# A change to a kernel

A Trainium2 kernel in raw Bass. Each change is traced through the code before it is run; then its result is given, and at the end why.

## The inputs

From the reference program:

~~~python
D_MODEL = 1024
BATCH = 1
SEQ = 256
DEPTH = 2
N_A_LAYERS = max(1, DEPTH // 2)
N_B_LAYERS = DEPTH - N_A_LAYERS
D_RNN = 1536
N_RNN_BLOCKS = 16
RNN_BLOCK = D_RNN // N_RNN_BLOCKS
CONV_WIDTH = 4
RGLRU_C = 8.0
D_FF = -(-8 * D_MODEL // (3 * 256)) * 256
N_HEADS = 16
N_KV_GROUPS = 4
HEADS_PER_GROUP = N_HEADS // N_KV_GROUPS
D_QK = 96
D_V = 64
ROPE_DIMS = D_QK // 4
ROPE_THETA = 500000.0
CMP_BLOCK = 32
CMP_STRIDE = 16
CMP_HIDDEN = 256
SEL_BLOCK = 64
SEL_TOPK = 8
WINDOW = 512
Q_BLOCK = 128
N_BRANCH = 3
EPS = 1e-6
N_MIXERS = 2
N_A = (DEPTH + 1) // N_MIXERS
N_B = DEPTH // N_MIXERS
S5_WIDTH = D_MODEL
S5_GROUP = 16
S5_GROUPS = S5_WIDTH // S5_GROUP
S5_STATE = 64
S5_CHUNK = 128
S5_DT_MIN = 1e-3
S5_DT_MAX = 1e-1
N_HEADS_2 = 8
HEAD_DIM = D_MODEL // N_HEADS_2
ATTN_WIDTH = N_HEADS_2 * HEAD_DIM
MOBA_BLOCK = 256
MOBA_TOPK = 3
ROT_DIM = HEAD_DIM // 4
D_FF_2 = 2816
MACARON_WEIGHT = 0.5
_drawn_inputs = setup_inputs
def setup_inputs(seed=0):
    out = dict(first_inputs(seed))
    for name, value in second_inputs(seed + 1).items():
        if name != "x":
            out[name + "_2"] = value
    return out
def setup_inputs(seed=0):
    import zlib
    import numpy as np
    out = dict(_drawn_inputs(seed))
    spreads = {}
    factors = {'norm_g': 3.683,
     'a_conv_b': 3.6,
     'a_b_ra': 8.0,
     'a_b_ix': 8.0,
     'kv_norm_g': 8.0,
     'cmp_pos_k': 8.0,
     'cmp_pos_v': 3.093,
     'b_gate_bias': 8.0,
     'ffn_norm_2': 3.506,
     'mix_norm_2': 5.904,
     's5_a_re_2': 8.0,
     's5_b_re_2': 2.892,
     's5_b_im_2': 2.913,
     's5_c_re_2': 2.963,
     's5_c_im_2': 2.906,
     'moba_q_norm_2': 8.0,
     'moba_k_norm_2': 8.0}
    for name, (base, spread) in spreads.items():
        noise = np.random.default_rng([zlib.crc32(name.encode()), seed]).standard_normal(out[name].shape)
        drawn = base * np.exp(spread * noise) if base else spread * noise
        out[name] = __import__('jax').numpy.asarray(drawn.astype(out[name].dtype))
    for name, factor in factors.items():
        out[name] = (out[name] * factor).astype(out[name].dtype)
    return out
~~~

## The kernel

This version passes the check below. Parts that the changes do not touch are left out, as marked.

~~~python
from contextlib import ExitStack
import numpy as np
import concourse.bass as bass
import concourse.mybir as mybir
ALU = mybir.AluOpType
ACT = mybir.ActivationFunctionType
AX = mybir.AxisListType
F32 = mybir.dt.float32
F32R = mybir.dt.float32r
I32 = mybir.dt.int32
P = 128
T = 256
D = 1024
# ... lines 14 to 34 left out
NG = 4
CB = 32
CS = 16
NC = (T - CB) // CS + 1
# ... lines 39 to 76 left out
HALF = {"w8": 8 * P, "w22": 11 * P, "w12": 6 * P}
# ... lines 78 to 91 left out
UNITS = {
    "rglru": [("w8", 12), ("w12", 8)],
    "ffn": [("w8", 22), ("w22", 8)],
    "nsa": [("w8", 18)],
    "s5": [("w8", 12)],
    "moba": [("w8", 16)],
}
def number_phases(phases):
    units, at = [], {k: 0 for k in HALF}
# ... lines 101 to 120 left out
def two_blocks(nc, ins, out, phases):
    units = number_phases(phases)
    n_halves = 2 * len(units)
    with ExitStack() as ctx:
        def sem(name):
            return ctx.enter_context(nc.semaphore(name))
        base = (nc.sbuf_base + 31) // 32 * 32
        place = [base]
        def sb(name, shape, dt=F32, at=None):
            size = int(np.prod(shape[1:])) * 4
            size = (size + 31) // 32 * 32
            if at is None:
                at = place[0]
                place[0] += size
                assert place[0] <= nc.sbuf_usable_end, (name, place[0])
            return nc.alloc_sbuf_tensor_at(name, list(shape), dt, offset=at)
# ... lines 137 to 139 left out
            def sb(self, name, shape, dt=F32):
                size = (int(np.prod(shape[1:])) * 4 + 31) // 32 * 32
                t = sb(name, shape, dt, at=self.at)
                self.at += size
                assert self.at <= self.end, (name, self.at - self.end)
                return t
# ... lines 146 to 178 left out
        bank = [nc.alloc_psum_tensor(f"bank{b}", [P, 512], F32) for b in range(8)]
# ... lines 180 to 215 left out
        def half_size(half):
            return HALF[units[half // 2][0]]
# ... lines 218 to 226 left out
        WHOLE, LEFT, RIGHT = slice(0, P), slice(0, 64), slice(64, P)
# ... lines 228 to 265 left out
        early = Region(na.at, region[1])
        blk_k = early.sb("blk_k", [P, CB, NG * NC])
        blk_v = early.sb("blk_v", [P, CB // 2, NG * NC])
        vc_other = early.sb("vc_other", [P, 2, T])
        cmp_w = [early.sb(f"cmp_w{i}", [P, HALF["w8"]])[:, :] for i in range(5)]
        q_s = na.sb("q_s", [P, NH, T])
        qr_s = na.sb("qr_s", [P, NH, T])
        vc_s = na.sb("vc_s", [P, NG, 4, 64])
        na.at = max(na.at, early.at)
        early = Region(na.at, region[1])
        hid_t, gate_f = vc_other[:, 0, :], vc_other[0:48, 1, :]
        HID = (slice(0, NG * NC), slice(64, 64 + NG * NC))
        kc_raw = early.sb("kc_raw", [P, NG, T])
        vc_raw = early.sb("vc_raw", [P, 2, T])
        swap_s = [raw[i][:, UNIT_MAX - 2 * T:UNIT_MAX].rearrange("p (a t) -> p a t", a=2) for i in range(2)]
        turn_s = raw[2][:, UNIT_MAX - 2 * T:UNIT_MAX].rearrange("p (a t) -> p a t", a=2)
        prob = [na.sb(f"prob{i}", [P, 4, T]) for i in range(3)]
        cmp_w += [prob[i].rearrange("p a t -> p (a t)") for i in (2, 0, 1)]
        kk_s = na.sb("kk_s", [P, 2 * NG, T])
        v_sel = na.sb("v_sel", [P, 2, NG * 64])
        v_win = na.sb("v_win", [P, 2, NG * 64])
        na_tab = na.sb("na_tab", [P, NA_TAB])
        na_small = na.sb("na_small", [P, NA_SMALL])
        kc_s = na.sb("kc_s", [P, NG * 32])
        sc_rows = [[prob[2][:, i, :] for i in range(2)], [raw[i][:, HALF["w8"] * 2:HALF["w8"] * 2 + T] for i in range(2)]]
# ... lines 291 to 296 left out
        prob_c = late.sb("prob_c", [P, 2, NG, P])
        prob_t = [late.sb(f"prob_t{i}", [P, 2, 4, P]) for i in range(2)]
        hv_rep = prob_t[1]
# ... lines 300 to 305 left out
        v_s = mo.sb("v_s", [P, 2, D])
# ... lines 307 to 318 left out
        proj_read = sem("proj_read")
        pads_zero = sem("pads_zero")
        blk_made = sem("blk_made")
        cmp_gelu = sem("cmp_gelu")
# ... lines 323 to 331 left out
        cmp_late = sem("cmp_late")
        cmp_used = sem("cmp_used")
# ... lines 334 to 341 left out
        sc_read = sem("sc_read")
# ... lines 343 to 355 left out
        pv_done = sem("pv_done")
# ... lines 357 to 373 left out
        class Attention:
            def __init__(self, kind):
                self.nsa = kind == "nsa"
                self.branches = 2 if self.nsa else 1
                self.jobs = 8 if self.nsa else 4
                self.steps = self.jobs * self.branches
                self.step0, self.job0 = sub_n[kind], job_n[kind]
                self.prob = prob if self.nsa else mo_prob
                self.prob_t = prob_t if self.nsa else mo_prob_t
                tab = na_tab if self.nsa else mo_tab
                self.mask_in, self.mask, self.mask_ident = tab[:, 2 * T:3 * T + P], mask_s[:, 0:T], mask_s[:, T:T + P]
                self.ident = tab[:, 3 * T:3 * T + P]
                self.o_hi, self.o_lo = (hq_hi, hq_lo) if self.nsa else (mo_o_hi, mo_o_lo)
            def step(self, n):
                job, branch = divmod(n, self.branches)
                group, b = divmod(job, 2)
                return job, branch, group, b, P * (b + 1)
            def score_banks(self, n, keys):
                first = 2 * (n % 2)
                return [bank[first + a][:, :].rearrange("p (i k) -> p i k", k=keys) for a in range(keys // P)]
            def o_tile(self, group, b):
                tiles = slice(2 * group, 2 * group + 2) if self.nsa else slice(4 * group, 4 * group + 4)
                return tiles, slice(P * b, P * b + P)
# ... lines 397 to 401 left out
        def key_slot(branch, group):
            return 3 * branch + group if group < 3 else 6 + branch
        def query_slot(hd):
            group, i = divmod(hd, 4)
            return 3 * group + i if i < 3 else 12 + group
# ... lines 407 to 511 left out
        def _(sp):
# ... lines 513 to 531 left out
            def load_last_compression():
                for i in range(8, 12):
                    sp.wait_ge(cmp_used, i - 7)
                    sp.dma_start(cmp_w[i - 8], ins["cmp"][i]).then_inc(cmp_late, 16)
# ... lines 536 to 559 left out
        def _(pool):
# ... lines 561 to 655 left out
            class Turns:
# ... lines 657 to 681 left out
                def run(self, items):
                    base = self.n_turns
                    at = [None] * len(items)
                    for i, (src, _, ready) in enumerate(items):
                        pool.wait_ge(*ready)
                        at[i] = self.swap(src, (turned, base + i - 1) if base + i >= 2 else None)
# ... lines 688 to 690 left out
            def nsa_phase(ph):
                load_tables(ph)
                half0 = 2 * ph["u0"]
                base = proj_n["nsa"]
                def load_compression(i):
                    pool.wait_ge(half_used, half0 + i)
                    pool.dma_start(cmp_w[i], ins["cmp"][i]).then_inc(cmp_in[i // 4], 16)
                for i in range(3):
                    load_compression(i)
# ... lines 700 to 711 stand in the diff
                for i in range(6, 8):
                    pool.wait_ge(blk_made, 2 + 8 * (i - 6))
                    load_compression(i)
# ... lines 715 to 720 left out
                turns.run([(keys[0], keys[0], (proj_read, base + 4)), (keys[1], keys[1], (proj_read, base + 5)),
                           (keys[2], keys[2], (proj_read, base + 6)), (keys[3], keys[3], (joined[1], 48))])
                pool.wait_ge(cmp_used, 12)
                pool.memset(vc_s[:, :, :, :], 0.0).then_inc(pads_zero, 1)
# ... lines 725 to 730 left out
                def join_queries(i):
                    pool.wait_ge(proj_read, base + 13 + 3 * i)
# ... lines 733 to 735 left out
                def rotate_query(v, landed):
                    turns.rotate(query(v), qr_s[:, 2 * v:2 * v + 2, :], *landed)
# ... lines 738 to 741 left out
                swap_query(6, 4, (q_turned, 2))
                at3 = swap_query(3, 5, (q_turned, 3))
# ... lines 744 to 751 stand in the diff
            def moba_phase(ph):
                load_tables(ph)
# ... lines 754 to 825 left out
        def _(act):
# ... lines 827 to 909 left out
            def rglru_phase(ph):
# ... lines 911 to 941 left out
                def gelu_of_y(u):
                    act.wait_ge(y_scaled, u + 1)
                    y = y_gelu[:, 2 * u:2 * u + 2, :]
                    act.activation(y, y, ACT.Gelu_apprx_tanh).then_inc(y_made, 1)
# ... lines 946 to 974 left out
            def attention(att, at_step, behind_exps={}):
                def exps(n):
                    job, branch, group, b, keys = att.step(n)
                    act.wait_ge(negmax, att.step0 + n + 1)
                    if n >= 3:
                        act.wait_ge(prob_turned, att.step0 + n - 2)
                    p = att.prob[n % 3]
                    banks = att.score_banks(n, keys)
                    for i in range(4):
                        per = 4 // len(banks)
                        scale = 1.0 if att.nsa else qk_rstd[:, b, 4 * group + i:4 * group + i + 1]
                        act.activation(p[:, i, 0:keys], banks[i // per][:, i % per, :], ACT.Exp, bias=neg_s[n % 2][:, i:i + 1], scale=scale,
                                       accum_out=den_s[n % 2][:, i:i + 1]).then_inc(exp_made, 1)
                def keep(n):
                    job, branch, group, b, keys = att.step(n)
                    act.wait_ge(prob_turned, att.step0 + n + 1)
                    before = n // att.branches - (1 if att.branches == 2 else 2)
                    if before >= 0:
                        act.wait_ge(pv_done, att.job0 + before + 1)
                    for kt in range(b + 1):
                        act.activation(att.prob_t[n % 2][:, kt, :, :], bank[5 + kt][:, :].rearrange("p (i q) -> p i q", i=4),
                                       ACT.Copy).then_inc(prob_kept, 1)
                def hi_of_o(job):
                    group, b = divmod(job, 2)
                    tiles, tokens = att.o_tile(group, b)
                    width = 2 * P if att.nsa else 4 * P
                    act.wait_ge(pv_done, att.job0 + job + 1)
                    act.activation(att.o_hi[:, tiles, tokens], bank[(7, 4)[job % 2]][:, 0:width].rearrange("p (a q) -> p a q", q=P),
                                   ACT.Copy).then_inc(ohi_made, 1)
                for n in range(att.steps + 1):
                    if n < att.steps:
                        exps(n)
                    if n in behind_exps:
                        behind_exps[n]()
                    if n >= 1:
                        keep(n - 1)
                    if n in at_step:
                        at_step[n]()
                    if n >= 2 and (n - 1) % att.branches == att.branches - 1 and (n - 1) // att.branches >= 1:
                        hi_of_o((n - 1) // att.branches - 1)
                hi_of_o(att.jobs - 1)
            def nsa_phase(ph):
                half0 = 2 * ph["u0"]
                base = proj_n["nsa"]
                att = Attention("nsa")
                def copy_queries(u):
                    if u < 6:
                        act.wait_ge(proj_read, base + 11 + u)
                    else:
                        act.wait_ge(joined[2 + u - 6], 48)
                    act.activation(qr_s[0:96, 2 * u:2 * u + 2, :], q_s[0:96, 2 * u:2 * u + 2, :], ACT.Copy).then_inc(q_copied, 1)
# ... lines 1026 to 1029 left out
                def compressed_exps(part):
                    act.wait_ge(sc_ready, part + 1)
                    x = score_c[:, :, 8 * part:8 * part + 8, 0:NC]
                    act.activation(x, x, ACT.Exp).then_inc(sc_exp, 1)
                def compressed_probs(part):
# ... lines 1035 to 1040 stand in the diff
                        root(ph["norm"])
                        root_by_token("nsa")
                    if 2 <= j < 10:
                        act.activation(hq_hi[:, j - 2, :], h[:, j - 2, :], ACT.Copy, scale=gain("norm_10", j - 2)).then_inc(hqhi_made, 1)
# ... lines 1045 to 1072 stand in the diff
                att = Attention("moba")
                for j in range(22):
# ... lines 1075 to 1092 left out
                def last_weights():
                    for j in range(22, 24):
                        split_hi(half0 + j + SPLIT)
                attention(att, {}, {1: last_weights})
# ... lines 1097 to 1110 left out
            def s5_phase(ph):
# ... lines 1112 to 1119 left out
                def gelu(r):
                    act.wait_ge(ca_used, 2 * r + 2)
                    act.activation(u4_s[:, 2 * r:2 * r + 2, :, :], y_bank(r)[:, :].rearrange("p (k q c) -> p k q c", k=2, q=4),
                                   ACT.Gelu_apprx_tanh).then_inc(g_made, 1)
# ... lines 1124 to 1190 left out
        def _(dve):
# ... lines 1192 to 1222 left out
            def add_to_h(ph, m, psum):
                dve.scalar_tensor_tensor(h[:, m, :], psum[:, T:2 * T], ph["scale"], h[:, m, :], ALU.mult, ALU.add).then_inc(h_half, 1)
                halves_added[0] += 1
                dve.wait_ge(h_half, halves_added[0])
                dve.scalar_tensor_tensor(h[:, m, :], psum[:, 0:T], ph["scale"], h[:, m, :], ALU.mult, ALU.add)\
# ... lines 1228 to 1310 left out
            def ffn_phase(ph):
                half0 = 2 * ph["u0"]
                pairs0 = PAIRS * ph["f"]
                def pair(p, it=0):
# ... lines 1315 to 1337 left out
                    at = bass.ds(p * 2 * T + 4 * T * it, 2 * T) if p else slice(0, 2 * T)
# ... lines 1339 to 1360 left out
            def exp_tiny(out_ap, x, n):
# ... lines 1362 to 1375 left out
                own(dve.scalar_tensor_tensor(out_ap, p, 1.0, tiny_i[:, 0:n].bitcast(F32), ALU.add, ALU.mult))
# ... lines 1377 to 1495 left out
            def invert_by_token(kind):
# ... lines 1497 to 1503 stand in the diff
                    banks = att.score_banks(n, keys)
# ... lines 1505 to 1508 left out
                    else:
                        last = dve.scalar_tensor_tensor(neg_s[n % 2], max_s[n % 2], -1.0, qk_rstd[:, b, 4 * group:4 * group + 4], ALU.mult, ALU.mult)
                    last.then_inc(negmax, 1)
                def factor(n):
                    job, branch, group, b, keys = att.step(n)
# ... lines 1514 to 1516 left out
                    if att.nsa:
                        own(dve.reciprocal(den_s[n % 2], den_s[n % 2]))
                        g = gates_s[:, b, :].rearrange("p (h s) -> p h s", s=3)[:, 4 * group:4 * group + 4, 1 + branch]
# ... lines 1520 to 1522 left out
                    p = att.prob[n % 3][:, :, 0:keys]
                    dve.tensor_tensor(p, p, fac_s[n % 2][:, :, None].broadcast_to([P, 4, keys]), ALU.mult).then_inc(prob_made, 1)
                def lo_of_o(job):
                    group, b = divmod(job, 2)
                    tiles, tokens = att.o_tile(group, b)
                    width = 2 * P if att.nsa else 4 * P
                    dve.wait_ge(ohi_made, att.job0 + job + 1)
                    dve.tensor_tensor(att.o_lo[:, tiles, tokens], bank[(7, 4)[job % 2]][:, 0:width].rearrange("p (a q) -> p a q", q=P),
                                      att.o_hi[:, tiles, tokens].bitcast(F32), ALU.subtract).then_inc(o_made, 1)
                split_jobs = 0
# ... lines 1533 to 1538 stand in the diff
                        at_step[n]()
                    if n - 1 >= (split_jobs + 2) * att.branches:
                        lo_of_o(split_jobs)
                        split_jobs += 1
                for job in range(split_jobs, att.jobs):
                    lo_of_o(job)
            def nsa_phase(ph):
                half0 = 2 * ph["u0"]
                base = proj_n["nsa"]
# ... lines 1548 to 1556 left out
                def pairs_of_blocks():
                    for step in range(2):
                        rows = slice(64 * step, 64 * step + 64)
# ... lines 1560 to 1567 left out
                def keep_queries(u):
                    dve.wait_ge(half_used, half0 + 16 + 2 * u + 2)
                    dve.scalar_tensor_tensor(q_s[:, 2 * u:2 * u + 2, :], two(bank[NA_Q_BANKS[u]][:, :]), 96.0 ** -0.5,
                                             twice(rstd), ALU.mult, ALU.mult).then_inc(proj_read, 1)
# ... lines 1572 to 1579 left out
                def take(dst, psum, row):
                    return dve.tensor_tensor(dst, psum, row, ALU.mult)
                def masked_scores(part):
                    heads = slice(8 * part, 8 * part + 8)
                    turned_c = bank[(5, 4)[part]]
                    dve.wait_ge(sc_done, part + 1)
                    dve.wait_ge(pads_zero, 2)
                    for b in range(2):
                        for i in range(2):
                            dve.tensor_tensor(score_c[:, b, heads, 0:NC].rearrange("p (g e i) n -> p e g i n", g=2, e=2)[:, :, :, i, :],
                                              turned_c[:, P * (2 * b + i):P * (2 * b + i) + P].rearrange("p (e g n) -> p e g n", e=2, g=2)[:, :, :, 0:NC],
                                              na_tab[:, NA_CMASK + NC * b:NA_CMASK + NC * b + NC][:, None, None, :].broadcast_to([P, 2, 2, NC]),
                                              ALU.add).then_inc(sc_read, 1)
                def compressed_maxima(part):
                    heads = slice(8 * part, 8 * part + 8)
                    dve.wait_ge(sc_read, 4 * part + 4)
                    x, top = score_c[:, :, heads, 0:NC], cmp_max[:, :, heads]
                    own(dve.tensor_reduce(top, x, AX.X, ALU.max))
                    own(dve.tensor_scalar(top, top, -1e29, None, ALU.max))
                    dve.tensor_tensor(x, x, top[:, :, :, None].broadcast_to([P, 2, 8, NC]), ALU.subtract).then_inc(sc_ready, 1)
                def compressed_probs(part):
                    heads = slice(8 * part, 8 * part + 8)
                    x, den = score_c[:, :, heads, 0:NC], cmp_den[:, :, heads]
                    dve.wait_ge(sc_exp, part + 1)
                    own(dve.tensor_reduce(den, x, AX.X, ALU.add))
                    own(dve.tensor_scalar(den, den, 0.5, None, ALU.max))
                    own(dve.reciprocal(den, den))
                    dve.wait_ge(gates_made, 1)
                    g0 = gates_s[:, :, :].rearrange("p b (h s) -> p b h s", s=3)[:, :, heads, 0]
                    own(dve.tensor_tensor(den, den, g0, ALU.mult))
                    dve.tensor_tensor(x, x, den[:, :, :, None].broadcast_to([P, 2, 8, NC]), ALU.mult).then_inc(pc_made, 1)
# ... lines 1611 to 1616 stand in the diff
                        invert_by_token("nsa")
                    if 2 <= j < 10:
# ... lines 1619 to 1623 left out
                    if j == 1:
                        take(kc_raw[:, 0, :], bank[0][:, 0:T], rstd[:, :])
                        take(kc_raw[:, 1, :], bank[FIRST_BANK["nsa"]][:, T:2 * T], rstd[:, :]).then_inc(proj_read, 1)
                    if j == 2:
                        take(kc_raw[:, 2, :], bank[1][:, 0:T], rstd[:, :]).then_inc(proj_read, 1)
                    if j == 4:
                        take(vc_raw[:, :, :], two(bank[2][:, :]), twice(rstd)).then_inc(proj_read, 1)
                    if j in (6, 8, 10):
                        take(kk_s[:, j - 6:j - 4, :], two(bank[{6: 3, 8: 0, 10: 1}[j]][:, :]), twice(rstd)).then_inc(proj_read, 1)
                    if j in (12, 14):
                        dst, banks = (v_sel, v_win)[j // 2 - 6], NA_V_BANKS[j // 2 - 6]
                        for b in range(2):
                            dve.tensor_scalar(dst[:, b, :], bank[banks[b]][:, 0:T], rstd_tok[:, b:b + 1], None, ALU.mult)\
                               .then_inc(proj_read, 1)
                    if j == 7:
                        dve.wait_ge(tabs_in, 32)
                        dve.wait_ge(proj_read, base + 2)
                        dve.wait_ge(joined[0], 80)
                        blocks(blk_k, kc_raw, slice(0, P), 0, NG, na_small[:, 0:CB])
                    if j == 9:
                        dve.wait_ge(proj_read, base + 3)
# ... lines 1645 to 1653 left out
                    if j == 18:
                        dve.wait_ge(cmp_turned, 1)
                        dve.wait_ge(pads_zero, 1)
                        keys_t, values_t = (bank[5 + side][:, 0:2 * 64].rearrange("p (m n) -> p m n", m=2) for side in range(2))
# ... lines 1658 to 1665 left out
                    if j == 20:
# ... lines 1667 to 1671 left out
                        dve.wait_ge(pads_zero, 3)
                        for i in range(4):
# ... lines 1674 to 1696 stand in the diff
                def keep_values(u):
                    dve.wait_ge(half_used, half0 + 18 + 2 * u)
                    for b in range(2):
                        dve.tensor_scalar(v_s[:, b, T * u:T * u + T], bank[MO_V_BANKS[u][b]][:, 0:T], rstd_tok[:, b:b + 1],
                                          None, ALU.mult).then_inc(proj_read, 1)
# ... lines 1702 to 1729 left out
                def last_weights():
                    for j in range(22, 24):
                        split_lo(half0 + j + SPLIT)
                attention(Attention("moba"), {1: lambda: keep_values(3), 3: last_weights})
# ... lines 1734 to 1806 left out
            def s5_phase(ph):
# ... lines 1808 to 1818 left out
                def states(r):
                    tiles = slice(8 * r, 8 * r + 8)
# ... lines 1821 to 1902 left out
        def _(pe):
# ... lines 1904 to 1963 left out
            def ffn_phase(ph):
                half0 = 2 * ph["u0"]
                pairs0 = PAIRS * ph["f"]
                def pair(p, it=0):
                    half = half0 + 4 * p
                    for side in range(2):
                        psum = bank[2 * (p % 2) + side]
                        if p:
                            done = pairs0 + p - 1 + 2 * it
                            pe.wait_ge(up_scaled if side else gate_scaled, done)
                        if p == 0 and side == 0:
                            two_from_hg(half, [psum[:, 0:T], bank[FIRST_BANK["ffn"]][:, T:2 * T]], ph["hg"])
                        else:
                            for c in range(2):
                                from_hg(half + 2 * side + c, psum[:, c * T:(c + 1) * T], it)
                        if p == 0 and side == 0:
# ... lines 1980 to 2033 left out
            def rglru_phase(ph):
                half0 = 2 * ph["u0"]
                def gates(g):
# ... lines 2037 to 2042 left out
                    for side in range(2):
                        for i, rows in GATE_ORDER:
                            k, m = BD_TILES[i]
                            n = side * GT + m
                            psum = bank[5 + n // 2][rows, n % 2 * T:(n % 2 + 1) * T]
                            last = pe.matmul(psum, gate_w[:, (side * 4 + g) * 7 + i, rows], xc[:, slot + k, :],
                                             start=k == m, stop=(i, rows) not in GATE_OPEN)
                    last.then_inc(gates_done, 1)
                def project_recurrence(ph, half0):
                    def part(m, ks, used=0):
                        for k in ks:
                            hi, lo = weights(half0 + 2 * m + k // 6)
                            w = slice(k % 6 * P, k % 6 * P + P)
# ... lines 2056 to 2089 left out
            def token_major(half, side, psum):
                hi, lo = weights(half)
                for b in range(2):
                    t = slice(P * b, P * b + P)
                    for q in range(KT // 2):
                        k = side * (KT // 2) + q
                        w = slice(q * T, (q + 1) * T)
                        out_ap = psum[b][:, 0:T]
                        pe.matmul(out_ap, hg_hi[:, k, t], hi[:, w], start=k == 0, stop=False)
                        pe.matmul(out_ap, hg_lo[:, k, t], hi[:, w], start=False, stop=False)
                        last = pe.matmul(out_ap, hg_hi[:, k, t], lo[:, w], start=False, stop=k == KT - 1)
                last.then_inc(half_used, 1)
            def attention(att, score, pv, step_waits, after_scores, at_step):
                def scores(n):
                    job, branch, group, b, keys = att.step(n)
# ... lines 2105 to 2109 left out
                    for a, x in enumerate(banks):
                        pe.matmul(x, att.mask_ident, att.mask[:, T - keys:T][:, None, :].broadcast_to([P, per, keys]), start=True, stop=False)
                        for i in range(per):
                            q, k = score(branch, 4 * group + per * a + i, b)
                            last = pe.matmul(x[:, i, :], q, k[:, 0:keys], start=False, stop=i == per - 1)
                    last.then_inc(scores_done, 1)
                def turn(n):
                    job, branch, group, b, keys = att.step(n)
# ... lines 2118 to 2120 left out
                    for kt in range(b + 1):
                        for i in range(4):
                            last = pe.transpose(bank[5 + kt][:, P * i:P * i + P], att.prob[n % 3][:, i, P * kt:P * kt + P], att.ident)
                    last.then_inc(prob_turned, 1)
                def outputs(job):
                    group, b = divmod(job, 2)
                    pe.wait_ge(prob_kept, kept_at(att, (job + 1) * att.branches))
# ... lines 2128 to 2136 stand in the diff
                scores(1)
                if after_scores:
                    after_scores()
                for n in range(att.steps):
                    job = n // att.branches
                    if n + 2 < att.steps:
                        scores(n + 2)
                    if n in at_step:
                        at_step[n]()
                    if n % att.branches == 0 and job >= 1:
                        outputs(job - 1)
# ... lines 2148 to 2151 left out
            def nsa_phase(ph):
                half0 = 2 * ph["u0"]
                base = proj_n["nsa"]
                two_from_hg(half0, [bank[0][:, 0:T], bank[FIRST_BANK["nsa"]][:, T:2 * T]], ph["hg"])
                mean_square_by_token(ph["norm"])
                for j, b, c in ((2, 1, 0), (3, 2, 0), (4, 2, 1), (5, 3, 0), (6, 3, 1), (7, 0, 0), (8, 0, 1), (9, 1, 0), (10, 1, 1)):
                    if j in (7, 9):
                        pe.wait_ge(proj_read, base + 1 + (j == 9))
                    from_hg(half0 + j, bank[b][:, c * T:(c + 1) * T])
                for j in range(11, 15):
                    if j == 13:
                        pe.wait_ge(proj_read, base + 4)
                    token_major(half0 + j, (j - 11) % 2, [bank[i] for i in NA_V_BANKS[(j - 11) // 2]])
                pe.wait_ge(hq_made, KT)
                hi, lo = weights(half0 + 15)
                for k in range(KT):
# ... lines 2168 to 2174 stand in the diff
                    tok = 4 * i + q
                    slot = 2 * i if i < 4 else i - 4
                    return pe.matmul(bank[0][HID[0], 0:T], blk_k[0:96, tok, :], cmp_w[slot][0:96, T * q:T * q + T], start=tok == 0, stop=tok == CB - 1)
                def value_product(i, q):
                    pair = 4 * i + q
                    return pe.matmul(bank[1][HID[1], 0:T], blk_v[:, pair, :], cmp_w[2 * i + 1][:, T * q:T * q + T], start=pair == 0, stop=pair == CB // 2 - 1)
                for i in range(4):
                    pe.wait_ge(cmp_in[i // 2], 64)
                    for q in range(4):
                        keys = key_product(i, q)
                        values = value_product(i, q)
                    keys.then_inc(cmp_used, 1)
                    values.then_inc(cmp_used, 1)
                    if i == 1:
                        pe.wait_ge(logits_scaled, 1)
# ... lines 2190 to 2200 stand in the diff
                    pe.wait_ge(joined[2 + part], 48)
                    for e in range(2):
# ... lines 2203 to 2208 left out
                def compressed_turn(part):
                    pe.wait_ge(sc_rows_kept, 2 * part + 2)
                    for b in range(2):
                        for i in range(2):
                            last = pe.transpose(bank[(5, 4)[part]][:, P * (2 * b + i):P * (2 * b + i) + P], sc_rows[part][i][:, P * b:P * b + P],
                                                na_tab[:, 3 * T:3 * T + P])
                    last.then_inc(sc_done, 1)
                def compressed_probs(part):
                    pe.wait_ge(pc_made, part + 1)
                    if part:
                        pe.wait_ge(prob_kept, 12)
                    for b in range(2):
                        for a in range(2):
                            g = 2 * part + a
                            last = pe.transpose(bank[6][:, P * (2 * b + a):P * (2 * b + a) + P],
                                                score_c[:, b, 4 * g:4 * g + 4, :].rearrange("p h n -> p (h n)"), na_tab[:, 3 * T:3 * T + P])
# ... lines 2225 to 2230 stand in the diff
                    for k in range(KT):
# ... lines 2232 to 2243 stand in the diff
                            for m in range(2):
                                at = 64 * m
                                last = pe.transpose(bank[5 + side][:, at:at + NG * NC], hid_t[HID[side], P * m:P * m + P],
                                                    na_tab[HID[side], 3 * T + HID[side].start:3 * T + HID[side].stop])
# ... lines 2248 to 2257 left out
                                                 na_small[:, NA_W2V + 64 * m:NA_W2V + 64 * m + 64], start=m == 0, stop=m == 1)
                        last.then_inc(cmp_done, 1)
# ... lines 2260 to 2273 stand in the diff
                    pe.wait_ge(turned, turn_n["nsa"] + (4 if group < 2 else 8))
                    if n < 4:
# ... lines 2276 to 2294 stand in the diff
                half0 = 2 * ph["u0"]
# ... lines 2296 to 2311 left out
                att = Attention("moba")
                def values(u):
                    if u >= 2:
                        pe.wait_ge(proj_read, proj_n["moba"] + 2 * u)
# ... lines 2316 to 2333 left out
                key_scales()
# ... lines 2335 to 2346 stand in the diff
                    pe.wait_ge(mask_kept, 1 + ("nsa" in sub_n))
                def all_keys():
                    pe.wait_ge(k_scaled, 4)
                def all_values():
                    pe.wait_ge(proj_read, proj_n["moba"] + 8)
                attention(att, score, pv, step_waits, lambda: values(3), {0: all_keys, 1: all_values})
                project(ph, half0 + 24, 1, 8, mo_o,
                        lambda k: pe.wait_ge(o_made, job_n["moba"] + 2 * (k // 4) + 2))
            def s5_phase(ph):
                half0 = 2 * ph["u0"]
                def chunk_inputs(r):
# ... lines 2358 to 2360 left out
                    for kt in (2 * r, 2 * r + 1):
                        pe.wait_ge(ba_in[kt % 3], 16 * (kt // 3 + 1))
                        for q in range(4):
                            at = slice(CH * (4 * (kt % 2) + q), CH * (4 * (kt % 2) + q) + CH)
# ... lines 2365 to 2405 left out
                def gate_products(i, columns):
                    side, mp = divmod(i, 4)
                    hi, lo = weights(half0 + 8 + i)
                    for mm in columns:
                        m = 2 * mp + mm
                        if side == 0 and mm == columns[0]:
# ... lines 2412 to 2415 left out
                        for kk in range(4):
                            k = 4 * side + kk
                            if mp == 0 and mm == 0 and kk % 2 == 0:
                                pe.wait_ge(glo_made, k // 2 + 1)
                            w = slice((2 * kk + mm) * P, (2 * kk + mm + 1) * P)
# ... lines 2421 to 2477 left out
    kt = w.shape[0] // P
# ... lines 2479 to 2482 left out
def units_moving(w, cols):
    n = w.shape[1]
    return w.reshape(2, KT // 2, P, n // cols, cols).transpose(3, 2, 0, 1, 4).reshape(n // cols, P, KT * cols)
# ... lines 2486 to 2538 left out
def lay_out(i):
    gk, gv = NG * 96, NG * 64
    kv = i["kv_w"]
    k_cmp, v_cmp, k_sel, v_sel, k_win, v_win = np.split(kv, np.cumsum([gk, gv, gk, gv, gk]), axis=1)
# ... lines 2543 to 2618 left out
~~~

## The check

Each version is built for the chip and then run in the instruction-level simulator with its race detector on. The run must end, and the outputs must be finite and agree with the reference within bounds. A version can fail by a data race, a semaphore race, a deadlock, NaN or inf, wrong values, a read of memory that it has not written, or a refusal by the build. The simulator fills memory that was never written with NaN and refuses most reads of bytes that still belong to an earlier tile. The race detector takes semaphore waits and drains, with what follows from them, as order. Queue order serves between TensorE's matmuls and transposes, except in the row-tile case below; on another engine it does not order a compute instruction's write after an earlier compute instruction's read, whatever the distance. It also counts as data races, when nothing orders them, two engines on one PSUM bank and 32-partition quadrant, reads included; two matmuls from different row tiles of one tiling mode into one bank and quadrant; and two Pool instructions in which different Q7 cores both read or both write the same 16 partitions, the cores being counted from each operand's start partition. A wait on an engine's compute instruction covers its earlier compute instructions. Most reads of SBUF or PSUM bytes last written under another tensor's name are refused, padding included.

## Change 1, to the kernel above

~~~diff
--- before.py
+++ after.py
@@ -700,12 +700,11 @@
                 pool.wait_ge(proj_read, base + 2)
                 for p in range(3):
                     pool.dma_start(kc_raw[32 * p:32 * p + 32, 3, :], kc_raw[96:P, p, :]).then_inc(joined[0], 16)
-                for i in range(3, 5):
-                    load_compression(i)
                 pool.wait_ge(proj_read, base + 3)
                 for e in range(2):
                     pool.dma_start(vc_other[64 * e:64 * e + 64, :, :], vc_raw[64 - 64 * e:P - 64 * e, :, :]).then_inc(joined[0], 16)
-                load_compression(5)
+                for i in range(3, 6):
+                    load_compression(i)
                 pool.wait_ge(proj_read, base + 6)
                 for p in range(3):
                     pool.dma_start(kk_s[32 * p:32 * p + 32, 6:8, :], kk_s[96:P, p:p + 4:3, :]).then_inc(joined[1], 16)
@@ -744,8 +743,8 @@
                 at4 = swap_query(4, 6, (q_turned, 4))
                 rotate_query(3, at3)
                 join_queries(1)
+                rotate_query(4, at4)
                 at5 = swap_query(5, 7, (turned, turned0 + 5))
-                rotate_query(4, at4)
                 at7 = swap_query(7, 8, (turned, turned0 + 6))
                 rotate_query(5, at5)
                 rotate_query(7, at7)
@@ -1035,6 +1034,9 @@
                     act.wait_ge(pc_turned, part + 1)
                     act.activation(prob_c[:, :, 2 * part:2 * part + 2, :], bank[6][:, :].rearrange("p (b g q) -> p b g q", b=2, g=2),
                                    ACT.Copy).then_inc(pc_kept, 1)
+                def hidden(side):
+                    act.wait_ge(cmp_used, 12 - 4 * side)
+                    act.activation(hid_t[HID[side], :], bank[side][HID[side], 0:T], ACT.Gelu_apprx_tanh).then_inc(cmp_gelu, 1)
                 for j in range(26):
                     split_hi(half0 + j + SPLIT)
                     if j == 1:
@@ -1045,28 +1047,28 @@
                     if j == 13:
                         keep_mask(att, 2)
                     if j == 15:
-                        for side in (1, 0):
-                            act.wait_ge(cmp_used, 12 - 4 * side)
-                            act.activation(hid_t[HID[side], :], bank[side][HID[side], 0:T], ACT.Gelu_apprx_tanh).then_inc(cmp_gelu, 1)
+                        hidden(1)
                     if j == 18:
                         act.wait_ge(gate_lin, 2)
                         act.activation(gates_s[:, :, :], gates_s[:, :, :], ACT.Sigmoid).then_inc(gates_made, 1)
                     if j >= 16 and j % 2:
                         copy_queries((j - 16) // 2)
+                    if j == 17:
+                        hidden(0)
                     if j == 22:
                         copy_queries(6)
                     if j == 24:
                         rows_of_scores(0)
-                    if j == 25:
-                        compressed_exps(0)
                 def last_weights():
+                    compressed_exps(0)
                     for j in (26, 27):
                         split_hi(half0 + j + SPLIT)
+                    copy_queries(5)
                 def last_rows():
                     rows_of_scores(1)
                     copy_queries(7)
-                attention(att, {1: lambda: copy_queries(5), 2: last_rows, 7: lambda: compressed_exps(1), 9: lambda: compressed_probs(1)},
-                          {1: last_weights, 2: lambda: compressed_probs(0)})
+                attention(att, {7: lambda: compressed_exps(1)},
+                          {1: last_weights, 2: lambda: compressed_probs(0), 3: last_rows, 10: lambda: compressed_probs(1)})
                 project(ph, half0 + 28, 1)
             def moba_phase(ph):
                 half0 = 2 * ph["u0"]
@@ -1497,7 +1499,7 @@
                 dve.wait_ge(tok_rms_made, tok_n[kind] + 1)
                 dve.reciprocal(rstd_tok[:, :], rms_tok[:, :]).then_inc(tok_rstd_made, 1)
                 dve.wait_ge(tok_rstd_made, tok_n[kind] + 1)
-            def attention(att, at_step):
+            def attention(att, at_step, behind_maxima={}):
                 def maxima(n):
                     job, branch, group, b, keys = att.step(n)
                     dve.wait_ge(scores_done, att.step0 + n + 1)
@@ -1533,6 +1535,8 @@
                 for n in range(att.steps + 1):
                     if n < att.steps:
                         maxima(n)
+                    if n in behind_maxima:
+                        behind_maxima[n]()
                     if n >= 1:
                         factor(n - 1)
                     if n in at_step:
@@ -1611,6 +1615,8 @@
                 spills_done(dve, len(PREP_TILES[0]))
                 own(dve.memset(kc_raw[96:P, 3, :], 0.0))
                 for j in range(26):
+                    if j >= 16 and j % 2:
+                        keep_queries((j - 16) // 2)
                     split_lo(half0 + j + SPLIT)
                     if j == 1:
                         invert(ph["norm"])
@@ -1674,23 +1680,20 @@
                             rows = slice(32 * i, 32 * i + 32)
                             dve.tensor_copy(vc_s[rows, :, i, :], bank[6][rows, 0:NG * 64].rearrange("p (g v) -> p g v", g=NG))\
                                .then_inc(cmp_kept, 1)
-                    if j >= 16 and j % 2:
-                        keep_queries((j - 16) // 2)
                     if j in (19, 21, 23):
                         turn_queries((j - 19) // 2, (j - 19) // 2)
-                    if j == 24:
+                    if j == 25:
                         turn_queries(6, 3)
-                    if j == 25:
-                        masked_scores(0)
-                        compressed_maxima(0)
                 def last_weights():
                     for j in (26, 27):
                         split_lo(half0 + j + SPLIT)
                 def last_queries():
+                    compressed_maxima(0)
                     keep_queries(5)
                     compressed_probs(0)
-                attention(Attention("nsa"), {0: last_queries, 2: last_weights,
-                                             3: lambda: masked_scores(1), 6: lambda: compressed_maxima(1), 8: lambda: compressed_probs(1)})
+                attention(Attention("nsa"), {1: last_queries, 2: last_weights,
+                                             4: lambda: masked_scores(1), 6: lambda: compressed_maxima(1), 8: lambda: compressed_probs(1)},
+                          {1: lambda: masked_scores(0)})
                 project(ph, half0 + 28, 1)
             def moba_phase(ph):
                 half0 = 2 * ph["u0"]
@@ -2128,9 +2131,7 @@
                     if job >= 2:
                         pe.wait_ge(o_made, att.job0 + job - 1)
                     psum = bank[(7, 4)[job % 2]]
-                    for i in range(4):
-                        last = pv(psum, group, b, i)
-                    last.then_inc(pv_done, 1)
+                    pv(psum, group, b).then_inc(pv_done, 1)
                 def kept_at(att, n):
                     return kept0[0] + sum(att.step(x)[3] + 1 for x in range(n))
                 scores(0)
@@ -2168,7 +2169,7 @@
                     last = three_passes(bank[4][0:48, 0:T], hi[:, 48 * k:48 * k + 48], lo[:, 48 * k:48 * k + 48],
                                         hq_hi[:, k, :], hq_lo[:, k, :], k == 0, k == KT - 1)
                 last.then_inc(half_used, 1)
-                pe.wait_ge(proj_read, base + 10)
+                pe.wait_ge(proj_read, base + 6)
                 pe.wait_ge(tabs_in, 32)
                 pe.wait_ge(blk_made, 10)
                 def key_product(i, q):
@@ -2190,11 +2191,12 @@
                         for b in range(2):
                             last = pe.transpose(bank[4][:, T + 64 * b:T + 64 * b + 48], gate_f[:, P * b:P * b + P], na_tab[0:48, 3 * T:3 * T + 48])
                         last.then_inc(gate_turned, 1)
-                pe.wait_ge(cmp_late, 64)
-                for i in range(4, 8):
-                    for q in range(4):
-                        last = key_product(i, q)
-                    last.then_inc(cmp_used, 1)
+                def last_key_products():
+                    pe.wait_ge(cmp_late, 64)
+                    for i in range(4, 8):
+                        for q in range(4):
+                            last = key_product(i, q)
+                        last.then_inc(cmp_used, 1)
                 def compressed_rows(part):
                     pe.wait_ge(cmp_kept, 5)
                     pe.wait_ge(proj_read, base + 13 + 3 * part)
@@ -2225,6 +2227,8 @@
                     last.then_inc(pc_turned, 1)
                 def query_half(j):
                     u = (j - 16) // 2
+                    if j == 18:
+                        pe.wait_ge(proj_read, base + 10)
                     if j % 2 == 0 and u in NA_Q_FREED:
                         pe.wait_ge(proj_read, base + 11 + NA_Q_FREED[u])
                     hi, lo = weights(half0 + j)
@@ -2232,12 +2236,12 @@
                         last = three_passes(bank[NA_Q_BANKS[u]][:, j % 2 * T:(j % 2 + 1) * T], hi[:, P * k:P * k + P], lo[:, P * k:P * k + P],
                                             hq_hi[:, k, :], hq_lo[:, k, :], k == 0, k == KT - 1)
                     last.then_inc(half_used, 1)
-                for j in range(16, 26):
+                for j in range(16, 27):
                     query_half(j)
-                    if j == 23:
+                    if j == 17:
+                        last_key_products()
+                    if j == 24:
                         compressed_rows(0)
-                    if j == 24:
-                        compressed_turn(0)
                     if j == 18:
                         pe.wait_ge(cmp_gelu, 2)
                         for side in range(2):
@@ -2260,14 +2264,18 @@
                 att = Attention("nsa")
                 def score(branch, hd, b):
                     return qr_s[0:96, query_slot(hd), P * b:P * b + P], kk_s[0:96, key_slot(branch, hd // 4), :]
-                def pv(psum, group, b, i):
-                    out_ap = psum[64 * (i % 2):64 * (i % 2) + 64, P * (i // 2):P * (i // 2) + P]
-                    for branch in range(2):
-                        v = (v_sel, v_win)[branch]
-                        for kt in range(b + 1):
-                            pe.matmul(out_ap, v[:, kt, 64 * group:64 * group + 64], att.prob_t[branch][:, kt, i, :],
-                                      start=branch == 0 and kt == 0, stop=False)
-                    return pe.matmul(out_ap, vc_s[:, group, i, :], prob_c[:, b, group, :], start=False, stop=True)
+                def pv(psum, group, b):
+                    for i in (0, 2):
+                        cols = slice(64 * i, 64 * i + P)
+                        pe.matmul(psum[:, cols], vc_s[:, group, i:i + 2, :].rearrange("p i v -> p (i v)"), prob_c[:, b, group, :],
+                                  start=True, stop=False)
+                        for branch in range(2):
+                            v = (v_sel, v_win)[branch]
+                            for kt in range(b + 1):
+                                for e in range(2):
+                                    last = pe.matmul(psum[64 * e:64 * e + 64, cols], v[:, kt, 64 * group:64 * group + 64],
+                                                     att.prob_t[branch][:, kt, i + e, :], start=False, stop=branch == 1 and kt == b)
+                    return last
                 def step_waits(n):
                     group = att.step(n)[2]
                     pe.wait_ge(q_turned, 4)
@@ -2276,19 +2284,16 @@
                         pe.wait_ge(mask_kept, 1)
                         pe.wait_ge(proj_read, base + 13 + n)
                 def last_queries():
-                    query_half(26)
+                    compressed_turn(0)
                     query_half(27)
                 def kept_compressed(part):
                     pe.wait_ge(pc_kept, part + 1)
-                def rows_and_probs():
+                def rows_and_kept():
                     compressed_rows(1)
-                    compressed_probs(0)
-                def turned_and_kept():
-                    compressed_turn(1)
                     kept_compressed(0)
                 attention(att, score, pv, step_waits, last_queries,
-                          {1: rows_and_probs, 2: turned_and_kept,
-                           4: lambda: pe.wait_ge(sc_read, 8), 9: lambda: compressed_probs(1), 10: lambda: kept_compressed(1)})
+                          {0: lambda: pe.wait_ge(sc_read, 4), 1: lambda: compressed_probs(0),
+                           2: rows_and_kept, 3: lambda: compressed_turn(1), 4: lambda: pe.wait_ge(sc_read, 8), 9: lambda: compressed_probs(1), 10: lambda: kept_compressed(1)})
                 project(ph, half0 + 28, 1, 8, hq,
                         lambda k: pe.wait_ge(o_made, job_n["nsa"] + 2 * (k // 2) + 2))
             def moba_phase(ph):
@@ -2335,12 +2340,13 @@
                 values(2)
                 def score(branch, hd, b):
                     return qk_s[:, hd, P * b:P * b + P], qk_s[:, 8 + hd, :]
-                def pv(psum, group, b, i):
-                    hd = 4 * group + i
+                def pv(psum, group, b):
                     job = 2 * group + b
-                    for kt in range(b + 1):
-                        last = pe.matmul(psum[:, P * i:P * i + P], v_s[:, kt, P * hd:P * hd + P], att.prob_t[job % 2][:, kt, i, :],
-                                         start=kt == 0, stop=kt == b)
+                    for i in range(4):
+                        hd = 4 * group + i
+                        for kt in range(b + 1):
+                            last = pe.matmul(psum[:, P * i:P * i + P], v_s[:, kt, P * hd:P * hd + P], att.prob_t[job % 2][:, kt, i, :],
+                                             start=kt == 0, stop=kt == b)
                     return last
                 def step_waits(n):
                     pe.wait_ge(k_scaled, 2 * att.step(n)[2] + 2)
~~~

### Trace

1. Hunks in order.
- Pool: `load_compression(3)` and `(4)` move behind `proj_read` base+3 (`cmp_w[3..5]`, `cmp_in`). `rotate_query(4)` moves ahead of the swap of pair 5.
- ACT: `hidden(side)` is split out. Side 1 stays at j=15; side 0 goes to j=17, behind `copy_queries(0)`. `compressed_exps(0)`, `copy_queries(5)`, `last_rows` and `compressed_probs(1)` move to other attention steps.
- DVE: a `behind_maxima` hook is added. `keep_queries` moves ahead of `split_lo`, `turn_queries(6, 3)` to j=25, `masked_scores(0)` behind maxima 1, `last_queries` to step 1, `masked_scores(1)` to step 4.
- PE: `pv` takes whole jobs, and the nsa form starts with an M=128 matmul. The base+10 wait moves to j=18. The key products of i=4..7 move behind `query_half(17)`. `query_half(26)` joins the loop. `compressed_rows`/`compressed_turn` shift.

2. Pool loads. PE waits `cmp_in[i // 2]` at 64, which is four loads of 16, and `cmp_in[i // 4]` still gets four each. Base+3 comes from DVE at j=4, which needs none of these weights. The loads come later but complete.

3. Pool rotation. The swap of pair 5 waits `(turned, turned0 + 5)` and the swap of 7 waits `turned0 + 6`. With keys giving 4, pair 3 gives 5 and pair 4 gives 6, and both are now issued before the swap of 5. `rotate_query(4, at4)` needs the swap of 4, already issued. No cycle appears.

4. PE base+6 wait. Counting `proj_read`: j=1, 2, 4 give 1, 2, 3; j=6, 8, 10 give 4, 5, 6; the values give 7 to 10. Key and value products write banks 0 and 1, last read by DVE at counts 5 and 6. `token_major` at j=11 has no wait for 5 or 6, which suggests the value banks are others; `NA_V_BANKS` is left out.

5. Moved key products and memory. Which bytes do they read, and who may now write them? Regions: `early` starts at `na.at`, and `q_s = na.sb(...)` starts at the same address. Byte offsets from there:
- `blk_k`: 32*60*4 = 7680, so [0, 7680).
- `blk_v`: 16*60*4 = 3840, so [7680, 11520).
- `vc_other`: 2048, so [11520, 13568).
- `cmp_w[0]`: 4096, so [13568, 17664); `cmp_w[1]` [17664, 21760); `cmp_w[2]` [21760, 25856); `cmp_w[3]` [25856, 29952).
- `q_s`: NH is left out, but pairs 0 to 7 need 16 tiles, and 16*1024 = 16384 gives [0, 16384). `qr_s` is then [16384, 32768).

6. `q_s` against `blk_k`. `keep_queries(0)` waits `half_used` at half0+18, met by `query_half(17)`, which now precedes `last_key_products()`. It writes pair 0, [0, 2048), tokens 0 to 8 of 240 bytes each. The late products read tokens 16 to 31, [3840, 7680). Pair 1, [2048, 4096), touches token 16, but it waits for half 19, issued after the products on PE. This suspicion closes on the j=19 wait.

7. `qr_s` against `cmp_w`. ACT at j=17 runs `copy_queries(0)` first: `act.wait_ge(proj_read, base + 11 + u)`, u=0, then writes `qr_s[0:96, 0:2, :]`, bytes [16384, 18432). That covers the tail of `cmp_w[0]` (16384 to 17664) and the head of `cmp_w[1]` (17664 to 18432).
PE in `last_key_products` reads `cmp_w[slot][0:96, T * q:T * q + T]` with slot = i-4 = 0 for i=4 and 1 for i=5. For i=4, q=2 covers 15616 to 16640 and q=3 covers 16640 to 17664; for i=5, q=0 covers 17664 to 18688. Partitions 0 to 95 coincide too.

8. Is there an order? The chain is `query_half(17)` → `half_used` 18 → DVE `keep_queries(0)` → `proj_read` base+11 → ACT copy. `last_key_products()` is issued after `query_half(17)`, and a wait on that half covers only earlier PE instructions. Before the change, ACT waited `cmp_used` 12 at j=15 and the products preceded half 16, so two edges existed. Now `hidden(1)` waits 12-4 = 8, met by the first four trips, and `hidden(0)` waits 12 only after the copy in the same iteration. `pe.wait_ge(cmp_late, 64)` orders the reloads before PE reads, not before the ACT write. The `split_hi` body is left out, but no half used up to 17 can imply the later products. Nothing orders the ACT write after the PE reads.

9. The same write also meets the DMA from SP, `sp.dma_start(cmp_w[i - 8], ins["cmp"][i])` for i=8 and 9. ACT's `cmp_used` 8 orders the issue condition but not completion of that DMA; only PE waits `cmp_late` in the printed lines. This is a second unordered pair on the same bytes.

10. Does something hang before that? `keep_queries(0)` ahead of `split_lo(17+SPLIT)` needs half 17 split by then, so SPLIT ≥ 1; its value is left out. PE reaches half 17 without `cmp_used` 12. ACT `hidden(0)` waits 12, which PE delivers after half 17 from SP loads gated on `cmp_used` 1 to 4. No cycle is visible.

11. Attention steps. PE `compressed_turn(0)` writes bank 5. DVE reads it behind maxima 1, needing `scores(1)`, which was issued earlier; PE waits `sc_read` 4 before `turn(0)`. ACT `exps(2)` overwrites `prob[2]` only after `scores(2)`, issued after that transpose. At PE n=2, `kept_compressed(0)` is met by ACT step 2 ahead of `keep(1)`. At n=3, `compressed_turn(1)` needs ACT `last_rows` behind exps 3, ahead of `keep(2)`. At n=10, `pc_kept` 2 comes behind exps 10, which needs only `scores(10)`. All of these progress. The bank of `compressed_rows(1)` is left out, so whether `outputs(0)` at n=2 overwrites it before ACT reads is unsettled.

12. New `pv`. The M=128 start covers `psum[:, 0:128]`, rows 64e+v for heads i+e, matching the old layout. The start for i=2 clears the bank's bits, but the i=0 sums are already finished and, as the Trainium skill's PSUM page says, only bits are cleared, not data. The M=64 matmuls then add where bits are set. Values hold.

13. Weighing. The overlap in steps 7 and 8 exists on every schedule, since no edge runs from the late key products to `copy_queries(0)`. It is met at j=17, before any attention step. If the bytes did change first, wrong values would follow, but the detector should name the pair. The forecast is a data race between the ACT write of `qr_s` and the accesses to `cmp_w[0]`/`cmp_w[1]`.

Verdict before the run: it fails with a data race (chance of passing: 4 in 100).

### Result

The version read memory that it had not written, or went out of bounds.

~~~text
RuntimeError: Attempt to read data for sbuf tensor cmp_w0_107 (id: 64) accessed memory that's potentially conflicting with
  - qr_s_113 (line 136, 
~~~

## Trying a fix

Steps 7 to 9 of the trace found it. The message's cmp_w0_107 is `cmp_w[0]`, whose bytes from 16384 to 17664 `qr_s_113` shares, through `copy_queries(0)` at j=17. The message is cut behind "line 136". The copy must wait for `cmp_used` 12.

~~~diff
--- before.py
+++ after.py
@@ -1052,8 +1052,8 @@
                         act.wait_ge(gate_lin, 2)
                         act.activation(gates_s[:, :, :], gates_s[:, :, :], ACT.Sigmoid).then_inc(gates_made, 1)
+                    if j == 17:
+                        hidden(0)
                     if j >= 16 and j % 2:
                         copy_queries((j - 16) // 2)
-                    if j == 17:
-                        hidden(0)
                     if j == 22:
                         copy_queries(6)
~~~

With `hidden(0)` first, its wait for `cmp_used` 12 puts every copy into `qr_s` behind the late products, and through their `cmp_late` wait behind the reloads. No cycle appears: PE issues those products without needing `copy_queries(0)`. The count of `cmp_gelu` is unchanged. The main risk is a second fault behind this one, in the moved attention steps or in left-out banks such as those of `compressed_rows(1)`. Chance of passing: 77 in 100.

The patched version passed the check.

The pass confirms that with `copy_queries(0)` behind `hidden(0)` no check fires; the patched version was not run on a chip. It cures the fault and keeps the moved products. The sentence "The copy must wait for `cmp_used` 12." asks more than the bytes need. Of the late products, only those of trips i=4 and i=5 read bytes that pair 0 overwrites, so by the printed lines `act.wait_ge(cmp_used, 10)` ahead of the copy would also do; that form was not run. The patch gives up the overlap of the copy with trips i=6 and i=7. The byte ranges take NH as 16; its line is left out, and the message bears out only that the two tensors overlap.

## Why change 1 failed

The check's rule decides: most reads of bytes last written under another tensor's name are refused, and this matmul's read is one of them. Here the ACT write into `qr_s` landed before a late product read `cmp_w[0]`.

A chip would be exposed too: its engines are ordered only by semaphores, so PE could multiply by query values. That is not run.

The trace in hindsight. Steps 7 and 8 reached the cause: the overlap, the missing edge and the `cmp_used` waits are right. Step 13 chose the wrong class: "If the bytes did change first, wrong values would follow, but the detector should name the pair."

It assumed that the race report comes first, and passed over the rule on bytes written under another name. A copy that lands first ends the run at PE's read, not in wrong values. Step 8 had already shown that DVE and ACT could run ahead while PE still had 16 late products to issue; whether the write would land first was left open.

Two smaller slips did not change the forecast. In step 1, `copy_queries(5)` does not go to another attention step: it stays at step 1 and moves ahead of `keep(0)`; and `compressed_exps(0)` comes from j=25 of the loop. In step 11, exps 10 does not need "only `scores(10)`": it also waits for `prob_turned` at `att.step0 + 8`, which `turn(7)` gives. The lines that call `turn` are left out, but the patched version ran to its end.

The second pair, in step 9, is real by the printed lines: the SP reloads of slots 0 and 1 against the same ACT write. The patched version orders it too, because PE waits for `cmp_late` 64 before the products that bring `cmp_used` to 12.

To carry over. When reads of an overlaid buffer move later, compute the byte ranges and check that each overlapping writer is still ordered, by a wait or an explicit drain or by what follows from them, after the last read of the bytes that it writes. Where writer and reader use different tensor names, weigh a refused read against a race report by asking whether the write can land first.
